# A change to a kernel

A Trainium2 kernel in raw Bass. Each change is traced through the code before it is run; then its result is given, and at the end why.

## The inputs

From the reference program:

~~~python
D_MODEL = 1024
BATCH = 1
SEQ = 256
DEPTH = 1
CHUNK = 64
Q_BLOCK = 128
A_HEADS = 8
A_HEAD_DIM = D_MODEL // 16
A_WIDTH = A_HEADS * A_HEAD_DIM
POOL_WINDOWS = (2, 4, 8, 16)
POOL_GROUPS = len(POOL_WINDOWS)
POOL_WIDTH = D_MODEL // 4
POOL_GROUP_DIM = POOL_WIDTH // POOL_GROUPS
CONV_WIDTH = D_MODEL // 4
CONV_K = 3
N_BRANCH = 3
MIX_WIDTH = A_WIDTH + POOL_WIDTH + CONV_WIDTH
D_FF = 4 * D_MODEL
RMS_EPS = 1e-6
NEG_INF = -1e30
IN_COLS = 3 * A_WIDTH + A_HEADS + POOL_WIDTH + 3 * CONV_WIDTH + N_BRANCH * D_MODEL
MIX_WIDTH_2 = D_MODEL
HEAD_DIM = 64
A_WIDTH_2 = D_MODEL // 4
B_WIDTH = D_MODEL // 2
C_WIDTH = D_MODEL // 4
A_HEADS_2 = A_WIDTH_2 // HEAD_DIM
B_HEADS = B_WIDTH // HEAD_DIM
C_GROUPS = C_WIDTH // HEAD_DIM
IN_COLS_2 = 2 * A_WIDTH_2 + 3 * B_WIDTH + 2 * C_WIDTH
CHUNK_2 = 128
MOBA_BLOCK = 256
MOBA_TOPK = 3
Q_BLK = 64
CONV_WIDTH_2 = 31
MEM_LEN = 256
X_HEADS = 4
X_HEAD_DIM = D_MODEL // X_HEADS
D_FF_2 = 4 * D_MODEL
EPS = 1e-6
def setup_inputs(seed=0):
    out = dict(first_inputs(seed))
    for name, value in second_inputs(seed + 1).items():
        if name != "x":
            out[name + "_2"] = value
    return out
def setup_inputs(seed=0):
    import zlib
    import numpy as np
    out = dict(_drawn_inputs(seed))
    spreads = {}
    factors = {'g_mix_post': 2.904,
     'g_ff_pre': 2.889,
     'g_ff_post': 3.222,
     'b_f': 64.0,
     'pool_scale': 2.904,
     'gate_ln_g_2': 14.076,
     'gate_ln_b_2': 35.165,
     'b_s_2': 25.903,
     'b_dw_2': 3.026,
     'conv_gn_b_2': 20.365,
     'conv_gn_g_2': 4.137,
     'post_ffn_g_2': 2.732}
    for name, (base, spread) in spreads.items():
        noise = np.random.default_rng([zlib.crc32(name.encode()), seed]).standard_normal(out[name].shape)
        drawn = base * np.exp(spread * noise) if base else spread * noise
        out[name] = __import__('jax').numpy.asarray(drawn.astype(out[name].dtype))
    for name, factor in factors.items():
        out[name] = (out[name] * factor).astype(out[name].dtype)
    return out
~~~

## The kernel

This version passes the check below. Parts that the changes do not touch are left out, as marked.

~~~python
from contextlib import ExitStack, contextmanager
import numpy as np
import concourse.bass as bass
import concourse.mybir as mybir
from concourse.alu_op_type import AluOpType as ALU
F32 = mybir.dt.float32
F32R = mybir.dt.float32r
ACT = mybir.ActivationFunctionType
AX = mybir.AxisListType
P = 128
D = 1024
S = 256
NT = S // P
KD = D // P
UK = 2
UN = 512
RING = 4
NEG = -1e30
EPS = 1e-6
NH, DH = 8, 64
XH, XD = 4, 256
# ... lines 22 to 27 stand in the diff
    def value(self):
        return self.n if self.turn is None else self.turn * self.per + self.n
def done(instruction, counter):
    instruction.then_inc(counter.sem, 1)
    counter.n += 1
    return (counter, counter.value())
def wait(engine, *marks):
    for counter, value in marks:
        engine.wait_ge(counter.sem, value)
# ... lines 37 to 46 left out
        c.turn, c.n = None, starts[c] + per * turns
def as_f32(ap):
    return ap.bitcast(F32)
# ... lines 50 to 52 left out
def emit(nc, t, out, ctx):
    pe, act, dve, pool, sp = nc.tensor, nc.scalar, nc.vector, nc.gpsimd, nc.sync
    def sb(name, shape, dt=F32):
        return ctx.enter_context(nc.sbuf_tensor(name, [P] + shape, dt))
# ... lines 57 to 64 left out
    h_f32 = sb("h_f32", [KD, S])
    h_hi = sb("h_hi", [KD, S], F32R)
    h_lo = sb("h_lo", [KD, S], F32R)
    br_hi = sb("branch_hi", [KD, S], F32R)
    br_lo = sb("branch_lo", [KD, S], F32R)
    mem_k = sb("mem_k", [KD, S])
    mem_v = sb("mem_v", [NT, D])
    gates = sb("gates", [3 * KD, S])
# ... lines 73 to 76 left out
    soft = sb("softmax", [2, 384])
    probT = sb("prob_T", [2, 512])
    rows = sb("post_rows", [2, D])
    rowtmp = sb("row_tmp", [D])
# ... lines 81 to 96 stand in the diff
    stats6 = sb("bn_stats", [2, 6])
    w_fl = sb("w_fl", [KD, NH])
    fl = sb("forget_logits", [NT, NH])
    logf = sb("log_f", [NT, NH])
# ... lines 101 to 103 left out
    bf_row = sb("b_f_row", [NH])
# ... lines 105 to 107 left out
    ws_T = sb("w_s_T", [4, P])
    bs_row = sb("b_s_rows", [2, P])
    ln_rows = sb("gate_ln_rows", [2, 256])
    bank = [ctx.enter_context(nc.psum_tensor(f"bank{b}", [P, UN], F32)) for b in range(8)]
# ... lines 112 to 115 left out
    used = ctx.enter_context(nc.semaphore("used"))
    ada_used = ctx.enter_context(nc.semaphore("ada_used"))
    PE, AC, VE, PO = counter("pe_done"), counter("act_done"), counter("dve_done"), counter("pool_done")
    def arrivals(name):
        c = counter(name)
        def start(engine, dst, src):
            engine.dma_start(dst, src).then_inc(c.sem, 16)
            c.n += 16
            return (c, c.n)
        return start
    def AV(ins):
        return done(ins, VE)
    def AA(ins):
        return done(ins, AC)
    def then_v(ins):
        m = done(ins, VE)
        wait(dve, m)
        return m
# ... lines 134 to 139 left out
    def load(u, slot, src):
        if not (isinstance(u, int) and u < RING):
            sp.wait_ge(lo_done, u - (RING - 1))
        sp.dma_start(raw[:, slot], src).then_inc(raw_in[slot], 16)
    def load_ada(a, src):
        u, slot = a
        if not (isinstance(u, int) and u < 2):
            sp.wait_ge(ada_used, u - 1)
        sp.dma_start(ada_raw[:, slot], src).then_inc(ada_in[slot], 16)
# ... lines 149 to 159 left out
            with sp.Fori(peel, slabs) as i:
                one(i)
        return u0 + slabs * RING
    def load_list(u0, srcs):
# ... lines 164 to 197 stand in the diff
    u = load_slabs(u, 3, w_in, ada0=4)
    u = load_slabs(u, 5, w_in, c0=1544, ada0=7)
    u = load_slabs(u, 3, w_in, c0=1544 + 5 * UN)
    u = load_slabs(u, 2, w_br)
    u = load_slabs(u, 2, t["w_out"][0])
    FF_STEPS = 8
# ... lines 204 to 224 left out
    def then_p(ins):
        m = done(ins, PO)
        wait(pool, m)
        return m
    then_p(pool.memset(ident[:, :], 0.0))
    ident_ok = then_p(pool.affine_select(out=ident[:, :], in_=ident[:, :], compare_op=ALU.not_equal, fill=1.0, base=0,
                                       pattern=[[-1, P]], channel_multiplier=1))
    ones_ok = then_p(pool.memset(ones[:, :], 1.0))
    then_p(pool.memset(upper[:, :], 1.0))
    upper_ok = then_p(pool.affine_select(out=upper[:, 0:P], in_=upper[:, 0:P], compare_op=ALU.is_ge, fill=0.0, base=0,
                                       pattern=[[1, P]], channel_multiplier=-1))
    then_p(pool.memset(mask[:, :], 0.0))
    mask_ok = then_p(pool.affine_select(out=mask[:, :], in_=mask[:, :], compare_op=ALU.is_ge, fill=8 * NEG, base=P,
                                      pattern=[[-1, S]], channel_multiplier=1))
    then_p(pool.iota(dist[:, :], pattern=[[1, S]], base=-P, channel_multiplier=-1,
                     allow_small_or_imprecise_dtypes=True))
    dist_ok = then_p(pool.affine_select(out=dist[:, :], in_=dist[:, :], compare_op=ALU.is_ge, fill=NEG, base=P,
                                      pattern=[[-1, S]], channel_multiplier=1))
# ... lines 243 to 249 left out
        wpool_in = ld_wp(pool, wpool[s:s + 64, g // 2, s:s + 64], t["w_pool"][0][g])
    iota_ok = then_p(pool.iota(cnt16[:, 2, :], pattern=[[1, 16]], base=1, channel_multiplier=0,
                               allow_small_or_imprecise_dtypes=True))
    for g, w in enumerate(WINDOWS):
# ... lines 254 to 260 stand in the diff
        a, kc = ada_sum["slab"], ada_sum["kc"]
        if a >= A_SLABS:
            return
# ... lines 264 to 272 left out
        else:
            wait(dve, ada_sum["last"])
            ins = dve.scalar_tensor_tensor(out=acc, in0=w, scalar=silu_c[:, kc:kc + 1], in1=acc,
                                           op0=ALU.mult, op1=ALU.add)
        ada_sum["last"] = AV(ins)
        if k == UK - 1:
            wait(dve, ada_sum["last"])
# ... lines 280 to 284 left out
    def split(u, slot):
        first = isinstance(u, int) and u < RING
# ... lines 287 to 291 left out
        dve.tensor_tensor(lo[:, slot], raw[:, slot], as_f32(hi[:, slot]), ALU.subtract).then_inc(lo_done, 1)
# ... lines 293 to 298 left out
    bank_free = [[] for _ in range(8)]
    def claim(*banks):
        for b in banks:
            wait(pe, *bank_free[b])
            bank_free[b] = []
    def three_passes(out_ap, a_hi, a_lo, b_hi, b_lo, start, stop, skip=False):
        pe.matmul(out_ap, a_hi, b_hi, start=start, stop=False, skip_group_check=skip)
        pe.matmul(out_ap, a_hi, b_lo, start=False, stop=False, skip_group_check=skip)
        return pe.matmul(out_ap, a_lo, b_hi, start=False, stop=stop, skip_group_check=skip)
    def unit_tokens(slot, k0, in_hi, in_lo, outs, first, last, cols=slice(0, UN), start_first=True):
# ... lines 309 to 315 left out
    def unit_features(slot, k0, in_hi, in_lo, banks, first, last, tiles=4):
        for k in range(UK):
            for f in range(tiles):
                o = banks[f // 2][:, (f % 2) * S:(f % 2) * S + S]
                fc = slice(f * P, f * P + P)
                mm = three_passes(o, hi[:, slot, k, fc], lo[:, slot, k, fc], in_hi[:, k0 + k, :], in_lo[:, k0 + k, :],
                                  first and k == 0 and f % 2 == 0, last and k == UK - 1, skip=True)
        return mm
    at = [0]
    parity = [0]
    def next_unit(kind, *args, **kw):
# ... lines 327 to 329 left out
        kind(slot, *args, **kw).then_inc(used, 1)
        at[0] += 1
        split_next()
    def used_up_to(u):
        return (UsedMark, u)
    UsedMark = Counter(used)
    def slab(kind, in_hi, in_lo, between=None, before=None):
        b0 = 2 * parity[0]
        parity[0] ^= 1
        claim(b0, b0 + 1)
        for j in range(RING):
            if before:
                before(j)
            next_unit(kind, UK * j, in_hi, in_lo, [bank[b0], bank[b0 + 1]] if kind is unit_features
                      else [bank[b0][:, :], bank[b0 + 1][:, :]], first=(j == 0), last=(j == RING - 1))
# ... lines 345 to 402 stand in the diff
        dst_hi = h_hi if dst_hi is None else dst_hi
        dst_lo = h_lo if dst_lo is None else dst_lo
        wait(dve, ready)
        then_v(dve.tensor_copy(dst_hi[:, ks, :], src[:, ks, :]))
        return AV(dve.tensor_tensor(dst_lo[:, ks, :], src[:, ks, :], as_f32(dst_hi[:, ks, :]), ALU.subtract))
    def evac_copy(b0, ready, dst):
        wait(act, ready)
        m0 = AA(act.copy(dst(0), bank[b0][:, :]))
        wait(dve, ready)
        m1 = AV(dve.tensor_copy(dst(1), bank[b0 + 1][:, :]))
        bank_free[b0], bank_free[b0 + 1] = [m0], [m1]
# ... lines 414 to 439 stand in the diff
        for s in range(n_slabs):
            for j in range(4):
                mm = pe.matmul(bank[b][:, c0 + 4 * s + j:c0 + 4 * s + j + 1], ada_acc[:, slot + s, j * P:j * P + P],
                               ones[:, 0:1], start=True, stop=True, skip_group_check=True)
        return done(mm, PE)
    def load_row(dst, name, c0=0, group=None):
        return (group or arrivals(name + "_row_in"))(act, dst, t[name][0:1, c0:c0 + D].broadcast_to([P, D]))
    def ada_row(slot, dst, gain_in):
        claim(6, 7)
        for s in range(2):
            mm = pe.matmul(bank[6 + s][:, :], ones[:, :], ada_acc[:, slot + s, :], start=True, stop=True)
        ps = done(mm, PE)
        wait(dve, ps, gain_in)
        for s in range(2):
            cs = slice(s * UN, s * UN + UN)
            added = AV(dve.tensor_tensor(dst[:, cs], dst[:, cs], bank[6 + s][:, :], ALU.add))
            wait(dve, added)
# ... lines 457 to 478 stand in the diff
    k_ok = evac_copy(b0, ps, lambda i: pair(kT, 2 * i))
    claim(4)
    wait(pe, small_in)
    for tt in range(NT):
        for k in range(KD):
            mm = pe.matmul(bank[4][:, tt * NH:tt * NH + NH], h_f32[:, k, tt * P:tt * P + P], w_fl[:, k, :],
                           start=(k == 0), stop=(k == KD - 1))
    fl_ps = done(mm, PE)
    wait(dve, fl_ps, small_in)
    for tt in range(NT):
        m = AV(dve.tensor_tensor(fl[:, tt, :], bank[4][:, tt * NH:tt * NH + NH], bf_row[:, :], ALU.add))
    wait(dve, m)
    bank_free[4] = [m]
# ... lines 492 to 502 left out
    b0, ps = slab(unit_tokens, h_hi, h_lo)
# ... lines 504 to 512 left out
    bank_free[4] = [cum_ok]
# ... lines 514 to 530 left out
        ps = done(mm, PE)
# ... lines 532 to 572 left out
        ps = done(mm, PE)
# ... lines 574 to 584 left out
        ps = done(mm, PE)
        bank_free[7] = [m1]
        return to_branch(6, slice(0, S), tile, ps)
    def to_branch(b, cols, tile, ps, scale=None, n=1):
        dst_hi = br_hi[:, tile:tile + n].rearrange("p a s -> p (a s)")
        dst_lo = br_lo[:, tile:tile + n].rearrange("p a s -> p (a s)")
        wait(act, ps)
        if scale is None:
            m = AA(act.copy(dst_hi, bank[b][:, cols]))
            wait(dve, m)
            m = AV(dve.tensor_tensor(dst_lo, bank[b][:, cols], as_f32(dst_hi), ALU.subtract))
        else:
            m = AA(act.activation(dst_hi, bank[b][:, cols], ACT.Copy, scale=scale))
            wait(dve, m)
            m = AV(dve.scalar_tensor_tensor(out=dst_lo, in0=bank[b][:, cols], scalar=scale, in1=as_f32(dst_hi),
                                            op0=ALU.mult, op1=ALU.subtract))
        bank_free[b] = [m]
        return m
# ... lines 603 to 619 left out
    att1_waits = [*q_ok, *k_ok, cum_ok, upper_ok, mask_ok]
# ... lines 621 to 626 left out
    wait(pe, ada_sum["ready"][7])
    ps_row, row0_ok = ada_row(0, gate_m_row, row_in)
    claim(4)
# ... lines 630 to 636 stand in the diff
    b0, ps = slab(unit_features, h_hi, h_lo)
    mixB_ok = evac_copy(b0, ps, lambda i: pair(mix, 4 + 2 * i))
    wait(dve, *mixA_ok, rcount_ok, pool_consts)
    pooled = soft_free = gates[:, 18:20]
    PADW = 16
    for tile in range(2):
# ... lines 643 to 645 left out
        src = pad_u[:, tile, 0:PADW + S]
        bufs = (win_a, win_b)
        for step in range(2 * tile + 2):
            shift = 2 ** step
# ... lines 650 to 656 left out
            src = dst
        for rows_, buf in ((slice(0, 64), low), (slice(64, P), src)):
            then_v(dve.tensor_tensor(pooled[rows_, tile, :], buf[rows_, PADW:PADW + S], rcount[rows_, tile, :],
                                     ALU.mult))
            pool_in = then_v(dve.tensor_tensor(pooled[rows_, tile, :], pooled[rows_, tile, :], mix[rows_, tile, :],
                                               ALU.subtract))
    claim(7)
    wait(pe, pool_in, wpool_in, wp_zero)
# ... lines 665 to 673 stand in the diff
    for tile in range(2):
# ... lines 675 to 681 stand in the diff
                then_v(dve.scalar_tensor_tensor(out=conv_y[:, tile, :], in0=pad_u[:, tile, k:k + S], scalar=wcol,
                                                in1=conv_y[:, tile, :], op0=ALU.mult, op1=ALU.add))
        conv_ok = then_v(dve.tensor_tensor(conv_y[:, tile, :], conv_y[:, tile, :], mix[:, 4 + tile, :], ALU.mult))
    conv_br = split_to_branch(conv_y, 6, 2, conv_ok)
    wait(act, conv_br)
    for s in range(6):
# ... lines 688 to 691 left out
        b0, ps = slab(unit_features, h_hi, h_lo, between=between)
# ... lines 693 to 697 left out
        if s == 1:
            assert ada_sum["slab"] == A_SLABS
            claim(4)
# ... lines 701 to 710 stand in the diff
            row_in = load_row(rowtmp[:, :], "g_ff_post", 0, ff_rows)
            _, row1_ok = ada_row(2, rows[:, 1, :], row_in)
    spare = soft_tmp = gates
    merged_ok = []
    for n in range(2):
        sets = ((0, 1), (2, 3), (4, 5)) if n == 0 else ((6, 7), (0, 1), (2, 3))
        got = []
        for br, (units, banks) in enumerate(zip(((0, 1), (2,), (3,)), sets)):
            claim(*banks)
            if n == 0:
                wait(pe, *(pair_state["branch"] if br == 0 else [pool_ok] if br == 1 else [conv_br]))
            for j in units:
                next_unit(unit_features, UK * j, br_hi, br_lo, [bank[b] for b in banks], first=(j == units[0]),
                          last=(j == units[-1]))
# ... lines 725 to 734 left out
            if br:
                for i in range(2):
                    wait(dve, got[-1])
                    acc = pair(h_f32, 4 * n + 2 * i)
                    m = AV(dve.tensor_tensor(acc, acc, pair(gates, KD * br + 4 * n + 2 * i), ALU.add))
                    got.append(m)
# ... lines 741 to 788 stand in the diff
            if isinstance(u, int) and u + RING >= UNITS:
                return
            split(u + RING, slot)
            if isinstance(u, int):
# ... lines 793 to 806 stand in the diff
                ins = dve.tensor_tensor(br_lo[:, f, :], hid[:, f, :], as_f32(br_hi[:, f, :]), ALU.subtract)
# ... lines 808 to 814 stand in the diff
                n = q // 2
# ... lines 816 to 855 stand in the diff
    k_ok = evac_copy(b0, ps, lambda i: pair(kT, 2 * i))
    b0, ps = slab(unit_tokens, h_hi, h_lo)
    v_ok = evac_copy(b0, ps, lambda i: v_tok[:, i, :])
# ... lines 859 to 864 left out
    b0, ps = slab(unit_features, h_hi, h_lo, between=att2_between(0))
# ... lines 866 to 872 left out
    for tile in range(2):
        glu = then_v(dve.tensor_tensor(pad_u[:, tile, PAD31:PAD31 + S], bank[b0][:, tile * S:tile * S + S],
                                       sig[:, tile, :], ALU.mult))
    bank_free[b0] = [glu]
# ... lines 877 to 886 stand in the diff
                                                in1=conv_y[:, tile, :], op0=ALU.mult, op1=ALU.add))
            if k == 0 and tile == 0:
                taps = [None, None]
            taps[tile] = m
    conv_done = m
    b0 = 2 * parity[0]
    parity[0] ^= 1
    claim(b0, b0 + 1)
    def unit_mixed(slot, k0, first, last):
        unit_features(slot, k0, h_hi, h_lo, [bank[b0]], first, last, tiles=2)
        return unit_tokens(slot, k0, h_hi, h_lo, [bank[b0 + 1][:, 0:S], bank[b0 + 1][:, S:2 * S]], first, last,
                           cols=slice(S, 2 * S), start_first=False)
# ... lines 899 to 902 left out
    ps = used_up_to(at[0])
# ... lines 904 to 907 left out
    bank_free[b0], bank_free[b0 + 1] = [u_ok], [v_gelu]
    wait(dve, v_gelu, small_in)
    for tt in range(NT):
# ... lines 911 to 917 stand in the diff
        then_v(dve.tensor_tensor(vg[:, tt, :], vg[:, tt, :], ln_rows[:, 0, :], ALU.mult))
        v_ln = then_v(dve.tensor_tensor(vg[:, tt, :], vg[:, tt, :], ln_rows[:, 1, :], ALU.add))
    claim(4)
    wait(pe, v_ln, wsT_ok)
    for h in range(4):
        for tt in range(NT):
            c0 = (h // 2) * S + tt * P
            mm = pe.matmul(bank[4][64 * (h % 2):64 * (h % 2) + 64, c0:c0 + P], vg[:, tt, h * 64:h * 64 + 64],
                           ws_T[:, h, :], start=True, stop=True)
    ps = done(mm, PE)
# ... lines 928 to 930 left out
        for tt in range(NT):
# ... lines 932 to 934 left out
    bank_free[4] = [m]
# ... lines 936 to 939 left out
    wait(pe, conv_done, pool_consts)
    conv2 = pair(mix, 4)
    ps = done(pe.matmul(bank[5][:, :], blockmean[:, :], conv2, start=True, stop=True), PE)
# ... lines 943 to 948 left out
    ps = done(pe.matmul(bank[5][:, :], blockmean[:, :], sq2, start=True, stop=True), PE)
    wait(dve, ps)
    m = AV(dve.tensor_scalar(sq2, bank[5][:, :], EPS, None, ALU.add))
    bank_free[5] = [m]
    wait(act, m)
    m = AA(act.activation(sq2, sq2, ACT.Sqrt))
    wait(dve, m)
    then_v(dve.reciprocal(sq2, sq2))
    m = then_v(dve.tensor_tensor(conv2, conv2, sq2, ALU.mult))
# ... lines 958 to 964 stand in the diff
    claim(0, 1, 2, 3)
    for n, k in OUT2_ORDER:
# ... lines 967 to 977 stand in the diff
        claim(b)
        wait(pe, *xq_ok[h // 2])
        for tt in range(NT):
            for c in range(2):
                mm = pe.matmul(bank[b][:, tt * S:tt * S + S], xq[:, 2 * h + c, tt * P:tt * P + P],
                               mem_k[:, 2 * h + c, :], start=(c == 0), stop=(c == 1))
        ps = done(mm, PE)
        wait(dve, ps)
        for tt in range(NT):
# ... lines 987 to 991 left out
        for tt in range(NT):
            m = AA(act.activation(pr[:, tt, :], bank[b][:, tt * S:tt * S + S], ACT.Exp, bias=negmx[:, tt:tt + 1],
                                  scale=1.0 / 16, accum_out=rsum[:, tt:tt + 1]))
        bank_free[b] = [m]
        wait(dve, m)
        then_v(dve.reciprocal(rsum[:, 0:2], rsum[:, 0:2]))
        for tt in range(NT):
            m = AV(dve.tensor_scalar(pr[:, tt, :], pr[:, tt, :], rsum[:, tt:tt + 1], None, ALU.mult))
        return m
    def xattend(h, prob_ok):
# ... lines 1002 to 1008 left out
        ps = done(mm, PE)
        wait(act, ps)
        m = AA(act.copy(probT[:, h % 2, :], bank[6][:, :]))
        bank_free[6] = [m]
        claim(7)
        wait(pe, m)
        for c in range(2):
            for kt in range(NT):
                fc = slice(h * XD + c * P, h * XD + c * P + P)
                mm = pe.matmul(bank[7][:, c * S:c * S + S], mem_v[:, kt, fc], probT[:, h % 2, kt * S:kt * S + S],
# ... lines 1019 to 1021 left out
    b0, ps = slab(unit_features, h_hi, h_lo, before=wait_chunks(h_ready))
    xq_ok = [evac_copy(b0, ps, lambda i: pair(xq, 2 * i))]
    xp = {}
# ... lines 1025 to 1031 left out
    b0, ps = slab(unit_features, h_hi, h_lo, between=between)
    xq_ok.append(evac_copy(b0, ps, lambda i: pair(xq, 4 + 2 * i)))
    xp[2] = xscores(2)
    xp["o1"] = xattend(1, xp[1])
# ... lines 1036 to 1060 stand in the diff
        "pool_scale", "conv_w", "w_branch", "w_out", "w_ff1", "w_ff2", "mem_2", "pre_mix_g_2", "w_in_2",
        "gate_ln_g_2", "gate_ln_b_2", "w_s_2", "b_s_2", "w_dw_2", "b_dw_2", "conv_gn_g_2", "conv_gn_b_2", "w_out_2",
        "post_mix_g_2", "pre_x_g_2", "mem_g_2", "w_xq_2", "w_xkv_2", "w_xo_2", "post_x_g_2", "pre_ffn_g_2",
        "w_ff1_2", "w_ff2_2", "post_ffn_g_2"]
def kernel(**inputs):
    import concourse.bacc as bacc
    from concourse.bass_utils import run_bass_kernel_spmd
    nc = bacc.Bacc("TRN2", target_bir_lowering=False, num_devices=1)
    arrays, aps = {}, {}
    for name in _INS:
        a = np.ascontiguousarray(inputs[name])
# ... lines 1072 to 1077 stand in the diff
~~~

## The check

Each version is built for the chip and then run in the instruction-level simulator with its race detector on. The run must end, and the outputs must be finite and agree with the reference within bounds. A version can fail by a data race, a semaphore race, a deadlock, NaN or inf, wrong values, a read of memory that it has not written, or a refusal by the build. The simulator fills memory that was never written with NaN and refuses most reads of bytes that still belong to an earlier tile.

## Change 1, to the kernel above

~~~diff
--- before.py
+++ after.py
@@ -22,6 +22,15 @@
 WINDOWS = (2, 4, 8, 16)
 TAPS3, TAPS31 = 3, 31
 A_SLABS = 12
+COLUMNS = (("c", 8), ("mem_g_2", 8), ("g_mix_pre", 8), ("b_ada", 48), ("g_ff_pre", 8), ("pre_mix_g_2", 8),
+           ("pre_x_g_2", 8), ("pre_ffn_g_2", 8), ("w_dw_2", 62), ("conv_w", 6), ("pool_scale", 2), ("b_dw_2", 2),
+           ("conv_gn_g_2", 2), ("conv_gn_b_2", 2))
+COL_AT = dict(zip([n for n, _ in COLUMNS], np.cumsum([0] + [k for _, k in COLUMNS]).tolist()))
+N_COLS = sum(k for _, k in COLUMNS)
+G_MEM, G_MIX, B_ADA, G_FF, G_MIX2, G_X2, G_FF2 = (COL_AT[n] for n in (
+    "mem_g_2", "g_mix_pre", "b_ada", "g_ff_pre", "pre_mix_g_2", "pre_x_g_2", "pre_ffn_g_2"))
+W_DW, W_CONV, C_POOL, C_BDW, C_GNG, C_GNB = (COL_AT[n] for n in (
+    "w_dw_2", "conv_w", "pool_scale", "b_dw_2", "conv_gn_g_2", "conv_gn_b_2"))
 class Counter:
     def __init__(self, sem):
         self.sem, self.n, self.turn, self.per = sem, 0, None, 0
@@ -81,16 +90,14 @@
     pad_u = sb("pad_u", [2, 30 + S])
     win_a = gates[:, 12:14].rearrange("p a s -> p (a s)")
     win_b = gates[:, 14:16].rearrange("p a s -> p (a s)")
-    vec_rows2 = gates[:, 18, 0:P]
-    vec_rows1 = gates[:, 19, 0:P]
     ident = sb("ident", [P])
     ones = sb("ones", [P])
     upper = sb("upper_ones", [2 * P])
     mask = sb("mask", [S])
     dist = sb("neg_dist", [S])
     blockmean = sb("block_mean", [P])
-    col1 = sb("cols1", [96])
-    col2 = sb("cols2", [76])
+    cols = sb("vector_columns", [N_COLS])
+    half = sb("minus_half", [2])
     adacol = sb("ada_cols", [32])
     silu_c = sb("silu_c", [KD])
     stat = sb("stat", [32])
@@ -164,34 +171,19 @@
         for n, src in enumerate(srcs):
             load(u0 + n, (u0 + n) % RING, src)
         return u0 + len(srcs)
-    ld_mem, ld_x = arrivals("mem_in"), arrivals("x_in")
-    memv = t["mem_2"][0].rearrange("(a p) d -> p a d", p=P)
     mem = gates[:, 8:16].rearrange("p a s -> p (a s)").rearrange("p (a d) -> p a d", a=NT)
-    mem_in = ld_mem(act, mem, memv)
-    ld_v1 = arrivals("vec1_in")
-    for r, name in ((0, "c"), (8, "mem_g_2"), (16, "g_mix_pre"), (24, "b_ada"), (72, "g_ff_pre"),
-                    (80, "pre_mix_g_2"), (88, "pre_x_g_2")):
-        src = t[name][0].rearrange("(a n) -> a n", n=P)
-        vec1_in = ld_v1(act, vec_rows1[r:r + src.shape[0], :], src)
-    x_in = ld_x(act, x[:, :, :], t["x"][0].rearrange("(a p) d -> p a d", p=P))
-    ld_v2 = arrivals("vec2_in")
-    for r, src in ((0, t["w_dw_2"][0].rearrange("k (a n) -> (k a) n", n=P)),
-                   (62, t["conv_w"][0].rearrange("k (a n) -> (k a) n", n=P)),
-                   (68, t["pool_scale"][0].rearrange("(a n) -> a n", n=P)),
-                   (70, t["b_dw_2"][0].rearrange("(a n) -> a n", n=P)),
-                   (72, t["conv_gn_g_2"][0].rearrange("(a n) -> a n", n=P)),
-                   (74, t["conv_gn_b_2"][0].rearrange("(a n) -> a n", n=P))):
-        vec2_in = ld_v2(act, vec_rows2[r:r + src.shape[0], :], src)
-    ld_ws, ld_sm = arrivals("w_s_in"), arrivals("small_in")
-    ws = gates[:, 16:18].rearrange("p a s -> p (a s)").rearrange("p (h s) -> p h s", h=4)
-    ws_in = ld_ws(act, ws, t["w_s_2"][0].rearrange("h t s -> t h s"))
-    ld_sm(act, w_fl[:, :, :], t["w_in"][0][:, 1536:1544].rearrange("(k p) n -> p k n", p=P))
-    ld_sm(act, bf_row[:, :], t["b_f"][0:1, :].broadcast_to([P, NH]))
+    cols_in = arrivals("cols_in")(act, cols[:, :], t["columns"])
+    mem_in = arrivals("mem_in")(act, mem, t["mem_2"][0].rearrange("(a p) d -> p a d", p=P))
+    x_in = arrivals("x_in")(act, x[:, :, :], t["x"][0].rearrange("(a p) d -> p a d", p=P))
+    ld_sm = arrivals("small_in")
+    ld_sm(pool, w_fl[:, :, :], t["w_in"][0][:, 3 * NH * DH:3 * NH * DH + NH].rearrange("(k p) n -> p k n", p=P))
+    ld_sm(pool, bf_row[:, :], t["b_f"][0:1, :].broadcast_to([P, NH]))
+    ld_sm(pool, ws_T[:, :, :], t["w_s_T"])
     for h in range(4):
-        small_in = ld_sm(act, bs_row[64 * (h % 2):64 * (h % 2) + 64, h // 2, :],
-                         t["b_s_2"][0][h:h + 1, :].broadcast_to([64, P]))
-    ld_sm(act, ln_rows[:, 0, :], t["gate_ln_g_2"].broadcast_to([P, 256]))
-    small_in = ld_sm(act, ln_rows[:, 1, :], t["gate_ln_b_2"].broadcast_to([P, 256]))
+        ld_sm(pool, bs_row[64 * (h % 2):64 * (h % 2) + 64, h // 2, :],
+              t["b_s_2"][0][h:h + 1, :].broadcast_to([64, P]))
+    ld_sm(pool, ln_rows[:, 0, :], t["gate_ln_g_2"].broadcast_to([P, 256]))
+    small_in = ld_sm(pool, ln_rows[:, 1, :], t["gate_ln_b_2"].broadcast_to([P, 256]))
     w_in, w_in2, w_br = t["w_in"][0], t["w_in_2"][0], t["w_branch"][0]
     GATE0 = 1544 + D
     u = load_slabs(0, 4, t["w_xkv_2"][0], ada0=0)
@@ -254,7 +246,11 @@
         s = 64 * (g % 2)
         then_p(pool.memset(rcount[s:s + 64, g // 2, 16:S], 1.0 / w))
         last = then_p(pool.tensor_scalar(cnt16[s:s + 64, g // 2, :], cnt16[s:s + 64, 2, :], float(w), None, ALU.min))
+    then_p(pool.memset(half[:, :], -0.5))
     pool_consts = then_p(pool.memset(pad_u[:, :, :], 0.0))
+    wait(pool, small_in)
+    wsT_ok = then_p(pool.affine_select(out=ws_T[:, :, :], in_=ws_T[:, :, :], compare_op=ALU.is_ge, fill=0.0, base=0,
+                                       pattern=[[0, 4], [1, P]], channel_multiplier=-1))
     split_at = [0]
     ada_sum = {"slab": 0, "kc": 0, "last": None, "free": [None] * 4, "ready": {}}
     def ada_op():
@@ -345,58 +341,60 @@
             if between:
                 between(j)
         return b0, used_up_to(at[0])
-    wait(pe, ident_ok, vec1_in)
-    mm = pe.transpose(bank[4][:, 0:96], vec_rows1[0:96, :], ident[0:96, 0:96])
-    cols1_ps = done(mm, PE)
-    wait(dve, cols1_ps)
-    cols1_ok = AV(dve.tensor_copy(col1[:, :], bank[4][:, 0:96]))
-    wait(act, cols1_ok)
-    silu_ok = AA(act.activation(silu_c[:, :], col1[:, 0:8], ACT.Silu))
-    G_MEM, G_MIX, B_ADA, G_FF, G_MIX2, G_X2 = 8, 16, 24, 72, 80, 88
-    W_DW, W_CONV, C_POOL, C_BDW, C_GNG, C_GNB = 0, 62, 68, 70, 72, 74
-    def rstd_of(sumsq, tmp, out_ap, n):
-        then = AV(dve.tensor_scalar(tmp, sumsq, 1.0 / n, EPS, ALU.mult, ALU.add))
-        wait(act, then)
-        root = AA(act.activation(tmp, tmp, ACT.Sqrt))
-        wait(dve, root)
-        return then_v(dve.reciprocal(out_ap, tmp))
+    wait(act, cols_in)
+    silu_ok = AA(act.activation(silu_c[:, :], cols[:, 0:KD], ACT.Silu))
+    def rstd_of(sumsq, tmp, out_ap, n, ready):
+        wait(pool, *ready)
+        then_p(pool.tensor_scalar(tmp, sumsq, 1.0 / n, EPS, ALU.mult, ALU.add))
+        return then_p(pool.tensor_tensor(out_ap, tmp, half[:, 0:out_ap.shape[1]], ALU.pow))
     NORM = gates[:, 0:8].rearrange("p a s -> p (a s)").rearrange("p (a d) -> p a d", a=NT)
     JUNK = gates[:, 20:24].rearrange("p a s -> p (a s)")
-    def norm_transpose(src, gain, shift, ready, wait_pe_free=()):
-        wait(act, *ready)
+    def pre_norm(src, ready):
+        normed = []
         for tt in range(NT):
+            wait(act, *ready[tt])
             sq = AA(act.activation(JUNK, src[:, tt, :], ACT.Square, accum_out=stat[:, tt:tt + 1]))
             wait(act, sq)
-        wait(dve, sq)
-        rstd_of(stat[:, 0:2], stat[:, 2:4], stat[:, 4:6], D)
-        normed = []
-        for tt in range(NT):
+            rs = rstd_of(stat[:, tt:tt + 1], stat[:, 2 + tt:3 + tt], stat[:, 4 + tt:5 + tt], D, [sq])
+            wait(dve, *ready[tt], rs)
             normed.append(AV(dve.tensor_scalar(NORM[:, tt, :], src[:, tt, :], stat[:, 4 + tt:5 + tt], None, ALU.mult)))
-        marks = []
+        return normed
+    def turn(normed):
         claim(4, 5, 6, 7)
         for tt in range(NT):
             wait(pe, normed[tt])
             for k in range(KD):
-                b = bank[4 + k // 2]
                 c0 = (k % 2) * S + tt * P
-                turned = pe.transpose(b[:, c0:c0 + P], NORM[:, tt, k * P:k * P + P], ident[:, :])
-        turned = done(turned, PE)
+                turned = pe.transpose(bank[4 + k // 2][:, c0:c0 + P], NORM[:, tt, k * P:k * P + P], ident[:, :])
+        return done(turned, PE)
+    def chunk_ps(k):
+        return bank[4 + k // 2][:, (k % 2) * S:(k % 2) * S + S]
+    def gain_and_split(turned, gain, dst_hi, dst_lo):
+        marks = []
+        wait(act, turned)
+        for b in range(KD // 2):
+            for k in (2 * b, 2 * b + 1):
+                m = AA(act.activation(dst_hi[:, k, :], chunk_ps(k), ACT.Copy, scale=gain[:, k:k + 1]))
+            wait(dve, m)
+            for k in (2 * b, 2 * b + 1):
+                m = AV(dve.scalar_tensor_tensor(out=dst_lo[:, k, :], in0=chunk_ps(k), scalar=gain[:, k:k + 1],
+                                                in1=as_f32(dst_hi[:, k, :]), op0=ALU.mult, op1=ALU.subtract))
+            bank_free[4 + b] = [m]
+            marks.append(m)
+        return lambda k: marks[k // 2]
+    def affine_and_split(turned, gain, shift, hi_free=()):
         wait(act, turned)
         wait(dve, turned)
-        f32 = [None] * KD
+        f32 = []
         for k in range(KD):
-            src_ps = bank[4 + k // 2][:, (k % 2) * S:(k % 2) * S + S]
-            bias = 0.0 if shift is None else shift[:, k:k + 1]
             if (k // 2) % 2 == 0:
-                f32[k] = AA(act.activation(h_f32[:, k, :], src_ps, ACT.Identity, bias=bias, scale=gain[:, k:k + 1]))
-            elif shift is None:
-                f32[k] = AV(dve.tensor_scalar(h_f32[:, k, :], src_ps, gain[:, k:k + 1], None, ALU.mult))
+                f32.append(AA(act.activation(h_f32[:, k, :], chunk_ps(k), ACT.Identity, bias=shift[:, k:k + 1],
+                                             scale=gain[:, k:k + 1])))
             else:
-                f32[k] = AV(dve.tensor_scalar(h_f32[:, k, :], src_ps, gain[:, k:k + 1], shift[:, k:k + 1],
-                                              ALU.mult, ALU.add))
+                f32.append(AV(dve.tensor_scalar(h_f32[:, k, :], chunk_ps(k), gain[:, k:k + 1], shift[:, k:k + 1],
+                                                ALU.mult, ALU.add)))
             bank_free[4 + k // 2] = [f32[k]]
-        for k in range(0, KD, 2):
-            marks.append(split_act(slice(k, k + 2), f32[k + 1]))
+        marks = [split_act(slice(k, k + 2), f32[k + 1]) for k in range(0, KD, 2)]
         return lambda k: marks[k // 2]
     def split_act(ks, ready, src=None, dst_hi=None, dst_lo=None):
         src = h_f32 if src is None else src
@@ -414,26 +412,25 @@
         return [m0, m1]
     def pair(buf, k):
         return buf[:, k:k + 2].rearrange("p a s -> p (a s)")
-    m_ready = norm_transpose(mem, col1[:, G_MEM:G_MEM + KD], None, [mem_in, cols1_ok])
+    wait(act, cols_in)
+    wait(dve, cols_in)
+    wait(pool, pool_consts)
+    wait(pe, ident_ok)
+    turned = turn(pre_norm(mem, [[mem_in], [mem_in]]))
+    m_ready = gain_and_split(turned, cols[:, G_MEM:G_MEM + KD], br_hi, br_lo)
     wait(dve, silu_ok)
     for _ in range(RING):
         split_next()
     def wait_chunks(ready_of):
         return lambda j: wait(pe, ready_of(UK * j))
+    x_normed = None
     for n in range(2):
-        b0, ps = slab(unit_features, h_hi, h_lo, before=wait_chunks(m_ready) if n == 0 else None)
+        b0, ps = slab(unit_features, br_hi, br_lo, before=wait_chunks(m_ready) if n == 0 else None)
         evac_copy(b0, ps, lambda i: pair(mem_k, 4 * n + 2 * i))
-    claim(4, 5)
-    wait(pe, vec2_in, ws_in)
-    mm = pe.transpose(bank[4][:, 0:76], vec_rows2[0:76, :], ident[0:76, 0:76])
-    for h in range(4):
-        mm = pe.transpose(bank[5][:, h * P:h * P + P], ws[:, h, :], ident[:, :])
-    ps = done(mm, PE)
-    wait(dve, ps, upper_ok)
-    cols2_ok = AV(dve.tensor_copy(col2[:, :], bank[4][:, 0:76]))
-    for h in range(4):
-        wsT_ok = AV(dve.tensor_tensor(ws_T[:, h, :], bank[5][:, h * P:h * P + P], upper[:, 0:P], ALU.mult))
-    bank_free[4], bank_free[5] = [cols2_ok], [wsT_ok]
+        if n == 0:
+            x_normed = pre_norm(x, [[x_in], [x_in]])
+        else:
+            x_turned = turn(x_normed)
     wait(dve, pool_consts)
     rcount_ok = AV(dve.reciprocal(rcount[:, :, 0:16], cnt16[:, 0:2, :]))
     def ada_columns(slot, n_slabs, b, c0):
@@ -457,22 +454,23 @@
             bank_free[6 + s] = [added]
             m = AV(dve.tensor_tensor(dst[:, cs], dst[:, cs], rowtmp[:, cs], ALU.mult))
         return ps, m
-    b0, ps = slab(unit_tokens, h_hi, h_lo)
+    b0, ps = slab(unit_tokens, br_hi, br_lo)
     evac_copy(b0, ps, lambda i: mem_v[:, i, 0:UN])
     assert ada_sum["slab"] == 4
-    claim(4)
     wait(pe, ada_sum["ready"][3])
-    ps = ada_columns(0, 4, 4, 0)
+    b_col = 2 * parity[0]
+    claim(b_col)
+    ps = ada_columns(0, 4, b_col, 0)
     ada_sum["free"] = [ps] * 4
     wait(dve, ps)
-    then_v(dve.tensor_tensor(adacol[:, 0:16], bank[4][:, 0:16], col1[:, B_ADA:B_ADA + 16], ALU.add))
-    bank_free[4] = [(VE, VE.n)]
+    m = then_v(dve.tensor_tensor(adacol[:, 0:16], bank[b_col][:, 0:16], cols[:, B_ADA:B_ADA + 16], ALU.add))
+    bank_free[b_col] = [m]
     mixcols = then_v(dve.scalar_tensor_tensor(out=adacol[:, 8:16], in0=adacol[:, 8:16], scalar=1.0,
-                                              in1=col1[:, G_MIX:G_MIX + KD], op0=ALU.add, op1=ALU.mult))
+                                              in1=cols[:, G_MIX:G_MIX + KD], op0=ALU.add, op1=ALU.mult))
     wait(act, mixcols)
-    b0, ps = slab(unit_tokens, h_hi, h_lo)
+    h_ready = affine_and_split(x_turned, adacol[:, 8:16], adacol[:, 0:8])
+    b0, ps = slab(unit_tokens, br_hi, br_lo)
     evac_copy(b0, ps, lambda i: mem_v[:, i, UN:2 * UN])
-    h_ready = norm_transpose(x, adacol[:, 8:16], adacol[:, 0:8], [x_in])
     b0, ps = slab(unit_features, h_hi, h_lo, before=wait_chunks(h_ready))
     q_ok = evac_copy(b0, ps, lambda i: pair(qT, 2 * i))
     b0, ps = slab(unit_features, h_hi, h_lo)
@@ -630,7 +628,7 @@
     ps = ada_columns(2, 2, 4, 0)
     ada_sum["free"] = [ps] * 4
     wait(dve, ps)
-    m = AV(dve.tensor_tensor(adacol[:, 16:24], bank[4][:, 0:8], col1[:, B_ADA + 24:B_ADA + 32], ALU.add))
+    m = AV(dve.tensor_tensor(adacol[:, 16:24], bank[4][:, 0:8], cols[:, B_ADA + 24:B_ADA + 32], ALU.add))
     bank_free[4] = [m]
     b0, ps = slab(unit_features, h_hi, h_lo)
     mixA_ok = evac_copy(b0, ps, lambda i: pair(mix, 2 * i))
@@ -665,9 +663,8 @@
     for tile in range(2):
         mm = pe.matmul(bank[7][:, tile * S:tile * S + S], wpool[:, tile, :], pooled[:, tile, :], start=True, stop=True)
     ps = done(mm, PE)
-    wait(dve, cols2_ok)
     for tile in range(2):
-        pool_ok = to_branch(7, slice(tile * S, tile * S + S), 4 + tile, ps, scale=col2[:, C_POOL + tile:C_POOL + tile + 1])
+        pool_ok = to_branch(7, slice(tile * S, tile * S + S), 4 + tile, ps, scale=cols[:, C_POOL + tile:C_POOL + tile + 1])
         wait(act, pool_ok)
     wait(dve, *mixB_ok)
     conv_y = gates[:, 16:18]
@@ -675,7 +672,7 @@
         then_v(dve.memset(pad_u[:, tile, 0:TAPS3 - 1], 0.0))
         then_v(dve.tensor_tensor(pad_u[:, tile, TAPS3 - 1:TAPS3 - 1 + S], mix[:, 6 + tile, :], mix[:, 2 + tile, :], ALU.mult))
         for k in range(TAPS3):
-            wcol = col2[:, W_CONV + 2 * k + tile:W_CONV + 2 * k + tile + 1]
+            wcol = cols[:, W_CONV + 2 * k + tile:W_CONV + 2 * k + tile + 1]
             if k == 0:
                 then_v(dve.tensor_scalar(conv_y[:, tile, :], pad_u[:, tile, 0:S], wcol, None, ALU.mult))
             else:
@@ -701,10 +698,10 @@
             wait(pe, ada_sum["ready"][A_SLABS - 1])
             ps = ada_columns(0, 2, 4, 0)
             wait(dve, ps)
-            m = then_v(dve.tensor_tensor(adacol[:, 24:32], bank[4][:, 0:8], col1[:, B_ADA + 32:B_ADA + 40], ALU.add))
+            m = then_v(dve.tensor_tensor(adacol[:, 24:32], bank[4][:, 0:8], cols[:, B_ADA + 32:B_ADA + 40], ALU.add))
             bank_free[4] = [m]
             ffcols = then_v(dve.scalar_tensor_tensor(out=adacol[:, 24:32], in0=adacol[:, 24:32], scalar=1.0,
-                                                     in1=col1[:, G_FF:G_FF + KD], op0=ALU.add, op1=ALU.mult))
+                                                     in1=cols[:, G_FF:G_FF + KD], op0=ALU.add, op1=ALU.mult))
             wait(act, row0_ok)
             ff_rows = arrivals("ff_rows_in")
             load_row(rows[:, 1, :], "b_ada", 5 * D, ff_rows)
@@ -741,48 +738,44 @@
         for i in range(2):
             merged_ok.append(split_act(slice(4 * n + 2 * i, 4 * n + 2 * i + 2), got[-1]))
     parity[0] = 0
-    def post_norm(banks, ps, row, row_ok):
+    def post_half(n, banks, ps, row, row_ok):
         wait(act, ps)
+        wait(dve, row_ok)
         for tt in range(NT):
-            for n in range(2):
-                i = 20 + 2 * tt + n
-                sq = AA(act.activation(JUNK[:, 0:UN], bank[banks[n][tt]][:, :], ACT.Square,
-                                       accum_out=stat[:, i:i + 1]))
-                wait(act, sq)
-        wait(dve, sq, row_ok)
+            i = 20 + 2 * tt + n
+            sq = AA(act.activation(JUNK[:, tt * UN:tt * UN + UN], bank[banks[tt]][:, :], ACT.Square,
+                                   accum_out=stat[:, i:i + 1]))
+            wait(act, sq)
+            wait(dve, sq)
+            cs = slice(n * UN, n * UN + UN)
+            m = AV(dve.tensor_tensor(NORM[:, tt, cs], bank[banks[tt]][:, :], row[:, cs], ALU.mult))
+            bank_free[banks[tt]] = [m]
+        return sq, m
+    def post_sum(sq, scaled):
         sums = stat[:, 20:24].rearrange("p (a b) -> p a b", b=2)
-        then_v(dve.tensor_tensor(stat[:, 24:26], sums[:, :, 0], sums[:, :, 1], ALU.add))
-        rstd_of(stat[:, 24:26], stat[:, 26:28], stat[:, 28:30], D)
-        for tt in range(NT):
-            for n in range(2):
-                b, cs = banks[n][tt], slice(n * UN, n * UN + UN)
-                m = AV(dve.scalar_tensor_tensor(out=NORM[:, tt, cs], in0=bank[b][:, :], scalar=stat[:, 28 + tt:29 + tt],
-                                                in1=row[:, cs], op0=ALU.mult, op1=ALU.mult))
-                bank_free[b] = [m]
-            wait(dve, m)
-            m = AV(dve.tensor_tensor(x[:, tt, :], x[:, tt, :], NORM[:, tt, :], ALU.add))
-        return m
-    def out_projection(in_hi, in_lo, before=None):
-        banks = []
+        wait(pool, sq)
+        then_p(pool.tensor_tensor(stat[:, 24:26], sums[:, :, 0], sums[:, :, 1], ALU.add))
+        rs = rstd_of(stat[:, 24:26], stat[:, 26:28], stat[:, 28:30], D, [])
+        wait(dve, scaled, rs)
+        return [[AV(dve.scalar_tensor_tensor(out=x[:, tt, :], in0=NORM[:, tt, :], scalar=stat[:, 28 + tt:29 + tt],
+                                             in1=x[:, tt, :], op0=ALU.mult, op1=ALU.add))] for tt in range(NT)]
+    def out_projection(in_hi, in_lo, row, row_ok, before=None):
         for n in range(2):
             b0, ps = slab(unit_tokens, in_hi, in_lo, before=before if n == 0 else None)
-            banks.append((b0, b0 + 1))
-        return banks, ps
-    banks, ps = out_projection(h_hi, h_lo, before=lambda j: wait(pe, merged_ok[j]))
-    x_ok = post_norm(banks, ps, rows[:, 0, :], row0_ok)
+            half_done = post_half(n, (b0, b0 + 1), ps, row, row_ok)
+        return post_sum(*half_done)
+    x_ok = out_projection(h_hi, h_lo, rows[:, 0, :], row0_ok, before=lambda j: wait(pe, merged_ok[j]))
     def feed_forward(name, ready_of, row, row_ok):
         made = counter(name + "_made")
         first_used = at[0]
         hid = h_f32[:, 0:4]
         split_f = counter(name + "_relu")
-        def w1_slab(j, u, before=None):
+        def w1_slab(u, before=None):
             for q in range(RING):
                 pe.wait_ge(lo_done, u + (q + 1))
                 if before:
                     before(q)
-                if q == 0 and not isinstance(j, int):
-                    pass
-                unit_features(q, UK * q, h_hi, h_lo, [bank[0], bank[1]] , first=(q == 0),
+                unit_features(q, UK * q, h_hi, h_lo, [bank[0], bank[1]], first=(q == 0),
                               last=(q == RING - 1)).then_inc(used, 1)
                 split_ahead(u + q, q)
         def split_ahead(u, slot):
@@ -793,14 +786,18 @@
                 split_at[0] = u + RING + 1
         def take_hidden(j, u_end):
             act.wait_ge(used, u_end)
-            act.wait_ge(made.sem, j)
+            if not isinstance(j, int):
+                act.wait_ge(made.sem, j)
             for i in range(2):
                 act.activation(pair(hid, 2 * i), bank[i][:, :], ACT.Relu).then_inc(split_f.sem, 1)
-        def square_hidden(j, w2_end):
             for i in range(2):
                 dve.wait_ge(split_f.sem, j * 2 + (i + 1))
-                r, f = pair(hid, 2 * i), slice(2 * i, 2 * i + 2)
-                then_v(dve.tensor_tensor(r, r, r, ALU.mult))
+                r = pair(hid, 2 * i)
+                m = AV(dve.tensor_tensor(r, r, r, ALU.mult))
+            wait(dve, m)
+        def split_hidden(w2_end):
+            for i in range(2):
+                f = slice(2 * i, 2 * i + 2)
                 if i == 0 and w2_end is not None:
                     dve.wait_ge(used, w2_end)
                 then_v(dve.tensor_copy(br_hi[:, f, :], hid[:, f, :]))
@@ -808,7 +805,7 @@
                 m = AV(ins)
             wait(dve, m)
             dve.sem_inc(made.sem, 1)
-        def w2_step(j, u, first, last):
+        def w2_step(j, u, first, last, after=None):
             pe.wait_ge(made.sem, j + 1)
             for q in range(RING):
                 pe.wait_ge(lo_done, u + (q + 1))
@@ -816,40 +813,45 @@
                 unit_tokens(q, UK * (q % 2), br_hi, br_lo, [bank[4 + 2 * n][:, :], bank[5 + 2 * n][:, :]],
                             first=first and q % 2 == 0, last=last and q % 2 == 1).then_inc(used, 1)
                 split_ahead(u + q, q)
+                if after:
+                    after(q)
         u = at[0]
         assert u % RING == 0
         claim(0, 1, 4, 5, 6, 7)
-        w1_slab(0, u, before=lambda q: wait(pe, ready_of(UK * q)))
+        w1_slab(u, before=lambda q: wait(pe, ready_of(UK * q)))
         take_hidden(0, u + RING)
-        square_hidden(0, None)
+        split_hidden(None)
         u += RING
         def step(i, u, first):
             pe.wait_ge(split_f.sem, i * 2 + 2)
-            w1_slab(1, u)
+            w1_slab(u)
+            take_hidden(i + 1, u + RING)
             w2_step(i, u + RING, first, False)
-            take_hidden(i + 1, u + RING)
-            square_hidden(i + 1, u + 2 * RING)
+            split_hidden(u + 2 * RING)
         step(0, u, True)
         u += 2 * RING
         with loop(nc, FF_STEPS - 2, {VE: VE_PER_STEP}) as i:
             step(i + 1, i * (2 * RING) + u, False)
         u += (FF_STEPS - 2) * 2 * RING
         split_at[0] = u + RING
-        w2_step(FF_STEPS - 1, u, False, True)
+        half_done = []
+        def after(q):
+            if q % 2:
+                n = q // 2
+                half_done.append(post_half(n, (4 + 2 * n, 5 + 2 * n), used_up_to(u + q + 1), row, row_ok))
+        w2_step(FF_STEPS - 1, u, False, True, after)
         at[0] = u + RING
         bank_free[0] = bank_free[1] = [(split_f, 2 * FF_STEPS)]
         parity[0] = 0
-        return [(4, 5), (6, 7)], used_up_to(at[0])
+        return post_sum(*half_done[1])
     VE_PER_STEP = 6
     wait(act, ffcols)
-    h_ready = norm_transpose(x, adacol[:, 24:32], adacol[:, 16:24], [x_ok])
-    banks, ps = feed_forward("ff1", h_ready, rows[:, 1, :], row1_ok)
-    wait(act, x_ok)
+    h_ready = affine_and_split(turn(pre_norm(x, x_ok)), adacol[:, 24:32], adacol[:, 16:24])
     row_post_mix = load_row(rows[:, 0, :], "post_mix_g_2")
-    x_ok = post_norm(banks, ps, rows[:, 1, :], row1_ok)
-    wait(act, x_ok)
+    x_ok = feed_forward("ff1", h_ready, rows[:, 1, :], row1_ok)
+    wait(act, *x_ok[1])
     row_post_x = load_row(rows[:, 1, :], "post_x_g_2")
-    h_ready = norm_transpose(x, col1[:, G_MIX2:G_MIX2 + KD], None, [x_ok])
+    h_ready = gain_and_split(turn(pre_norm(x, x_ok)), cols[:, G_MIX2:G_MIX2 + KD], h_hi, h_lo)
     b0, ps = slab(unit_features, h_hi, h_lo, before=wait_chunks(h_ready))
     q_ok = evac_copy(b0, ps, lambda i: pair(qT, 2 * i))
     b0, ps = slab(unit_features, h_hi, h_lo)
@@ -877,10 +879,10 @@
     conv_y = mix[:, 4:6]
     for k in range(TAPS31):
         for tile in range(2):
-            wcol = col2[:, W_DW + 2 * k + tile:W_DW + 2 * k + tile + 1]
+            wcol = cols[:, W_DW + 2 * k + tile:W_DW + 2 * k + tile + 1]
             if k == 0:
                 m = AV(dve.tensor_scalar(conv_y[:, tile, :], pad_u[:, tile, 0:S], wcol,
-                                         col2[:, C_BDW + tile:C_BDW + tile + 1], ALU.mult, ALU.add))
+                                         cols[:, C_BDW + tile:C_BDW + tile + 1], ALU.mult, ALU.add))
             else:
                 wait(dve, taps[tile])
                 m = AV(dve.scalar_tensor_tensor(out=conv_y[:, tile, :], in0=pad_u[:, tile, k:k + S], scalar=wcol,
@@ -911,7 +913,8 @@
         then_v(dve.bn_stats(stats6[:, tt, :], vg[:, tt, :]))
         then_v(dve.bn_aggr(stat[:, 2 * tt:2 * tt + 2], stats6[:, tt, :]))
     var = stat[:, 0:4].rearrange("p (a b) -> p a b", b=2)[:, :, 1]
-    rstd_of(var, stat[:, 4:6], stat[:, 6:8], 1)
+    rs = rstd_of(var, stat[:, 4:6], stat[:, 6:8], 1, [(VE, VE.n)])
+    wait(dve, rs)
     for tt in range(NT):
         then_v(dve.tensor_scalar(vg[:, tt, :], vg[:, tt, :], stat[:, 2 * tt:2 * tt + 1], stat[:, 6 + tt:7 + tt],
                                  ALU.subtract, ALU.mult))
@@ -958,7 +961,7 @@
     wait(act, m)
     for tile in range(2):
         m = AA(act.activation(conv_y[:, tile, :], conv_y[:, tile, :], ACT.Silu,
-                              bias=col2[:, C_GNB + tile:C_GNB + tile + 1], scale=col2[:, C_GNG + tile:C_GNG + tile + 1]))
+                              bias=cols[:, C_GNB + tile:C_GNB + tile + 1], scale=cols[:, C_GNG + tile:C_GNG + tile + 1]))
     yc_ok = split_to_branch(conv_y, 6, 2, m)
     tiles_of = {0: 4, 1: 0, 2: 2, 3: 6}
     ready2 = {0: [ya_ok], 1: pair_state["branch"][0:2], 2: pair_state["branch"][2:4], 3: [yc_ok]}
@@ -967,11 +970,13 @@
         wait(pe, *ready2[k])
         next_unit(unit_tokens, tiles_of[k], br_hi, br_lo, [bank[2 * n][:, :], bank[2 * n + 1][:, :]],
                   first=(k == 1), last=(k == 3))
+        if k == 3:
+            half_done = post_half(n, (2 * n, 2 * n + 1), used_up_to(at[0]), rows[:, 0, :], row_post_mix)
     parity[0] = 0
-    x_ok = post_norm([(0, 1), (2, 3)], used_up_to(at[0]), rows[:, 0, :], row_post_mix)
-    wait(act, x_ok)
+    x_ok = post_sum(*half_done)
+    wait(act, *x_ok[1])
     row_post_ff = load_row(rows[:, 0, :], "post_ffn_g_2")
-    h_ready = norm_transpose(x, col1[:, G_X2:G_X2 + KD], None, [x_ok])
+    h_ready = gain_and_split(turn(pre_norm(x, x_ok)), cols[:, G_X2:G_X2 + KD], h_hi, h_lo)
     xq = mix
     def xscores(h):
         b = 4 + h % 2
@@ -1036,25 +1041,13 @@
     xp[3] = xscores(3)
     xp["o2"] = xattend(2, xp[2])
     xp["o3"] = xattend(3, xp[3])
-    banks, ps = out_projection(br_hi, br_lo, before=lambda j: wait(pe, xp[f"o{j}"]))
-    x_ok = post_norm(banks, ps, rows[:, 1, :], row_post_x)
-    G_FF2 = None
-    ld_g = arrivals("pre_ffn_in")
-    wait(act, cols1_ok)
-    pre_in = ld_g(act, vec_rows1[0:8, :], t["pre_ffn_g_2"][0].rearrange("(a n) -> a n", n=P))
-    claim(4)
-    wait(pe, pre_in)
-    ps = done(pe.transpose(bank[4][:, 0:8], vec_rows1[0:8, :], ident[0:8, 0:8]), PE)
-    wait(dve, ps)
-    m = AV(dve.tensor_copy(col1[:, 0:8], bank[4][:, 0:8]))
-    bank_free[4] = [m]
-    wait(act, m)
-    h_ready = norm_transpose(x, col1[:, 0:8], None, [x_ok])
-    banks, ps = feed_forward("ff2", h_ready, rows[:, 0, :], row_post_ff)
-    x_ok = post_norm(banks, ps, rows[:, 0, :], row_post_ff)
+    x_ok = out_projection(br_hi, br_lo, rows[:, 1, :], row_post_x, before=lambda j: wait(pe, xp[f"o{j}"]))
+    h_ready = gain_and_split(turn(pre_norm(x, x_ok)), cols[:, G_FF2:G_FF2 + KD], h_hi, h_lo)
+    x_ok = feed_forward("ff2", h_ready, rows[:, 0, :], row_post_ff)
     ld_out = arrivals("out_done")
-    wait(sp, x_ok)
-    out_done = ld_out(sp, out[0].rearrange("(a p) d -> p a d", p=P), x[:, :, :])
+    for tt in range(NT):
+        wait(sp, *x_ok[tt])
+        out_done = ld_out(sp, out[0][tt * P:tt * P + P, :], x[:, tt, :])
     wait(sp, out_done)
     assert at[0] == UNITS and split_at[0] == UNITS, (at, split_at, UNITS)
 _INS = ["x", "c", "w_ada", "b_ada", "g_mix_pre", "g_mix_post", "g_ff_pre", "g_ff_post", "w_in", "b_f", "w_pool",
@@ -1072,6 +1065,12 @@
         arrays[f"in_{name}"] = a
         aps[name] = nc.dram_tensor(f"in_{name}", a.shape, mybir.dt.from_np(a.dtype), kind="ExternalInput").ap()
     out = nc.dram_tensor("out", (1, S, D), F32, kind="ExternalOutput").ap()
+    packed = {"columns": np.ascontiguousarray(np.concatenate([np.asarray(inputs[n]).reshape(-1, P)
+                                                              for n, _ in COLUMNS]).T),
+              "w_s_T": np.ascontiguousarray(np.asarray(inputs["w_s_2"])[0].transpose(2, 0, 1))}
+    for name, a in packed.items():
+        arrays[f"in_{name}"] = a
+        aps[name] = nc.dram_tensor(f"in_{name}", a.shape, F32, kind="ExternalInput").ap()
     build(nc, aps, out)
     r = run_bass_kernel_spmd(nc, [arrays], core_ids=[0])
     return r.results[0]["out"]
~~~

### Trace

1. Hunks in order.
 - Constants: `COLUMNS`, `COL_AT`, offsets into one packed tile.
 - Tiles: `col1`, `col2` and the `vec_rows` views go; `cols` [P,180] and `half` [P,2] come.
 - Loads: `cols_in`, `mem_in`, `x_in` on act; small loads and `ws_T` on pool.
 - Pool setup: `half` memset; `wsT_ok` from an affine_select.
 - Norms: `pre_norm`, `turn`, `gain_and_split`, `affine_and_split`; rstd on pool by pow; banks 4 to 7.
 - Memory phase: `br_hi`/`br_lo` replace `h_hi`/`h_lo`; x is normed early; ada columns go to bank `2 * parity[0]`.
 - Several reads are renamed to `cols`.
 - `post_norm` becomes `post_half` and `post_sum`.
 - Feed-forward: `take_hidden` takes the squaring and moves before `w2_step`; `split_hidden` is what remains; a `made` wait becomes conditional.
 - Later phases follow the new helpers; the output goes in two DMAs; `kernel` packs two arrays.

2. Packed columns. The widths add to 8+8+8+48+8+8+8+8+62+6+2+2+2+2 = 180. `reshape(-1, P)` gives `w_dw_2` 62 rows, row 2k+tile, which matches `W_DW + 2 * k + tile`. The transpose gives [128,180]. Act and dve both wait for `cols_in` before any read except silu, which has its own wait. SBUF grows by ten floats.

3. `w_s_T` is `transpose(2, 0, 1)`, so [s,h,t]. The select keeps t - s >= 0, the same triangle as `upper`. `wait(pool, small_in)` covers the DMA, and `wait(pe, v_ln, wsT_ok)` still guards the reader.

4. Removed waits: dve loses `upper_ok`, but `wait(dve, pool_consts)` comes from a later pool instruction, each one waited by `then_p`. PE reads `ones` after `normed`, whose chain contains `rs` on pool after the ones memset. Ordered.

5. Pool rstd: `tmp` and `half` are SBUF fp32, so no PSUM operand reaches GpSimd. Each step ends in `then_p`. `half[:, 0:out_ap.shape[1]]` is one or two wide. `half` itself precedes `wait(pool, pool_consts)`. The Trainium skill does not say whether pow is accepted there; nothing printed contradicts it.

6. Does x norming overwrite NORM while PE still transposes mem? `gain_and_split` makes act wait `turned` and dve wait act, before the x scalings on dve. Those are ordered. Banks 4 to 7 hold x transposes until `affine_and_split`; the ada columns use another bank. Memory slabs use banks 0, 2, 0, so `b_col` is 2, and the next slab claims 2 with `bank_free[b_col] = [m]`. No clash. `h_hi` has no reader until then.

7. PSUM sharing in `gain_and_split`: act does both chunks of bank 4+b, then dve waits m and reads that bank while act goes to the next. In `post_half`, act squares bank tt and dve waits `sq` before reading. Different banks at any time.

8. `post_sum`: `scaled` is the last VE mark, and `rs` is waited. It writes x[tt]; `pre_norm` waits `ready[tt]` before it reads x and rewrites NORM[tt]. The stat columns 24 to 30 are rewritten only after later act and PE work that follows the old dve readers. Row loads: `row_post_mix` is issued on act after `pre_norm` made act wait both `x_ok` marks, and these follow the readers of `rows[:, 0]`.

9. VE count per loop trip. `take_hidden` has 2 `AV` (two squares); `split_hidden` has two copies and two subtractions, 4. Total 6 = `VE_PER_STEP`. Agrees.

10. Deadlock in the new order? Trip i: PE waits `split_f` 2i+2 and runs w1; act waits `used`, plus `made` >= i+1, which came from the earlier `split_hidden`. PE's `w2_step` needs the same `made`. DVE's `split_hidden` waits the w2 end, with the w2 splits queued ahead of it. No cycle.

11. Who protects `hid` from the next Relu? Take ff1, with u the first unit.
 - `take_hidden(0, u + RING)`: act waits `used` u+4 and writes `hid` twice, `split_f` reaching 2; dve squares `hid` in place.
 - `split_hidden(None)`: dve copies `hid` to `br_hi`, then reads `hid` again in `dve.tensor_tensor(br_lo[:, f, :], hid[:, f, :], ...)`, waits m, and `dve.sem_inc(made.sem, 1)`.
 - `step(0, u, True)`: PE waits `split_f` >= 2, runs the w1 slab, then `take_hidden(i + 1, u + RING)` with i = 0. So j = 1, a Python int.
 - The guard is `if not isinstance(j, int): act.wait_ge(made.sem, j)`. For j = 1 the wait is not emitted. The removed line emitted it for every j.
 Act then needs only `used` at the end of the second w1 slab before writing `hid`.

12. Could another chain order dve's reads before that Relu? The second slab's PE waits are `split_f` >= 2 (act's own first Relus, before the squaring) and `lo_done` >= u1+q+1, with u1 = u+4. The lo splits for units u1..u1+3 were emitted by `split_ahead(u + q, q)` inside the first w1 slab, so on dve's queue they stand ahead of the squares and of `split_hidden(None)`. Their increments say nothing about the later reads. The splits emitted in the second slab are for units u1+4 to u1+7; PE waits for those only in `w2_step`, after the used increments concerned. `load` waits lo_done >= unit - 3, so for unit u1+4+q that is lo_done u1+q+1, again an early split.

13. Lines 287 to 291 of `split` are left out. Whichever engine makes `hi`, the raw, hi and lo buffers depend on unit counts already reached, and the printed `lo_done` line is the only dve increment there. The PE wait on `made` >= 1 is in `w2_step(0)`, queued after the slab whose `used` act waits for. So no printed edge runs from dve's reads and squares of `hid` to act's second Relu.

14. Middle and last trips. In the loop `step(i + 1, ...)` calls `take_hidden` with a register expression, first value 2; the wait on `made` >= 2 is present, and it comes after `split_hidden` for step 1. The seventh hidden tile is likewise guarded. Only j = 1 is exposed, in ff1 and again in ff2. On time, PE's slab has 4·2·4·3 = 96 matmuls of 256 columns, which probably outlasts six dve instructions, so the values may be right; ordering by luck is still no ordering for a race detector.

15. The last `w2_step` with `after`: q = 1 gives banks 4, 5 at used u+2; q = 3 gives 6, 7 at used u+4. Each bank pair is complete then. `half_done[1]` is the later pair of marks. At the mixer output, `OUT2_ORDER` is left out, and its effect is not judged.

16. Weighing: packing, norm and bank hunks close. The unordered pair is act's Relu write to `hid` for j = 1 against dve's squares and `split_hidden` reads for j = 0, left bare by `isinstance(j, int)`. It is structural on every schedule. The forecast is a data race reported in ff1, with the numbers likely correct otherwise; the remaining doubt is whether the left-out split lines or the detector hide it.

Verdict before the run: it fails with a data race (chance of passing: 22 in 100).

### Result

The version failed with a data race.

~~~text
RaceCondition: Single-core race (core 0)
WRITE(h_f32) without proper synchronization with prior op READ(h_f32) which is DVE instruction #387, but this WRITE is only synchronized with DVE instructions through #383.
Prior Instruction I-4236 : DVE TensorTensor wait:S[dve_done]>=302 out=[dt.float32r@branch_lo_set:[[2048, 128], [1, 512]]] in=[dt.float32@h_f32_set:[[2048, 128], [1, 512]], dt.float32@branch_hi_set:[[2048, 128], [1, 512]]] op=AluOpType.subtract  update:S[dve_done]++1
Current Instruction I-4364 : ACT Activation wait:S[used]>=84 out=[dt.float32@h_f32_set:[[2048, 128], [1, 512]]] in=[dt.float32@bank0_set:[[512, 128], [1, 512]], 0, 1, 0] func=ActivationFunctionType.Relu  update:S[ff1_relu]++1
~~~

## Trying a fix

Step 11 found it. The write is I-4364, ACT's Relu into `h_f32` after only `used` >= 84; the read is I-4236, DVE #387, the subtract into `branch_lo`, beyond the ordered #383. `take_hidden` must wait on `made` for j = 1 too.

~~~diff
--- before.py
+++ after.py
@@ -787,6 +787,5 @@
         def take_hidden(j, u_end):
             act.wait_ge(used, u_end)
-            if not isinstance(j, int):
-                act.wait_ge(made.sem, j)
+            act.wait_ge(made.sem, j)
             for i in range(2):
                 act.activation(pair(hid, 2 * i), bank[i][:, :], ACT.Relu).then_inc(split_f.sem, 1)
~~~

With j = 1, ACT waits for the `made` increment that DVE issues after its last subtract, so squares and reads precede the Relu in both feed-forwards. The wait for 0 is trivial, as before the change. No cycle appears: `split_hidden(None)` needs only the first slab. `VE_PER_STEP` stays 6. The remaining doubt is a later fault hidden by this one, for example in the mixer output with `OUT2_ORDER` left out. Chance of passing: 80 in 100.

The patched version passed the check.

The pass confirms that the wait for tile 1 closes the reported race and that no later fault stops this check; the patched version was not run on a chip. This is a cure: the restored wait orders DVE's reads before the Relu. The zero wait for tile 0 returns and adds no order. The same line serves ff1 and ff2.

## Why change 1 failed

Before the change, `act.wait_ge(made.sem, j)` stood in `take_hidden` for every j. It protected these lines because `made` reaches 1 only after DVE's `wait(dve, m)`.

The rule that decides the case is in the Trainium skill's architecture page: engines run in parallel, and unsynchronized concurrent access to the same memory is a real hazard. A chip has no edge here either.

The trace in hindsight. Steps 11 to 13 decided it. The slab loads before ff1 number 4+3+5+3+2+2 = 19, or 76 units, so the second w1 slab ends at 84, the `used` value in the message.

Step 10 is false for trip 0: "plus `made` >= i+1". There i+1 is the integer 1 and no wait is emitted, as step 11 found.

Step 14's "it comes after `split_hidden` for step 1" holds only if it means hidden tile 1: `made` reaches 2 at the end of `step(0, u, True)`, before the loop.

Step 13 rested partly on the left-out lines of `split`; the message settles that they add no edge. Step 14's view that values may be right stays not run. Pow on GpSimd in step 5 passed the simulator in the patched version, which shows nothing about the chip.

To carry over. When a change makes a wait conditional, for example on an index being a Python integer, list every call with its index, peeled trips included, and check that each skipped wait was trivially met or covered by another edge.
